# A change to a kernel

A Trainium2 kernel in raw Bass. Each change is traced through the code before it is run; then its result is given, and at the end why.

## The inputs

From the reference program:

~~~python
D_MODEL = 1024
BATCH = 1
SEQ = 1024
DEPTH = 1
DEC_BATCH = 8
DEC_SEQ = 8
PAST_LEN = 4096
PAGE_SIZE = 128
N_META = 16
N_HEADS = 8
QK_NOPE = 64
QK_ROPE = 32
QK_HEAD = QK_NOPE + QK_ROPE
V_HEAD = D_MODEL // N_HEADS
Q_LORA = 3 * D_MODEL // 8
KV_LORA = D_MODEL // 4
POOL_WIDTH = D_MODEL // 2
POOL_WINDOWS = (2, 4, 8, 16)
POOL_GROUPS = len(POOL_WINDOWS)
POOL_GROUP_WIDTH = POOL_WIDTH // POOL_GROUPS
POOL_GROUP_OUT = D_MODEL // POOL_GROUPS
POOL_STATE = max(POOL_WINDOWS) - 1
D_FF = 4 * D_MODEL
ROPE_BASE = 10000.0
EPS = 1e-6
Q_BLOCK = 128
SCALE = QK_HEAD ** -0.5
IN_WIDTHS = (POOL_WIDTH, Q_LORA, KV_LORA, QK_ROPE, 2 * D_MODEL)
D_IN = sum(IN_WIDTHS)
IN_SPLITS = tuple(int(s) for s in np.cumsum(IN_WIDTHS)[:-1])
kernel_name = "hybrid_pool_mla_decoder_step"
_drawn_inputs = setup_inputs
def setup_inputs(seed: int = 0) -> dict:
    key = jax.random.key(seed)
    ks = jax.random.split(key, 26)
    n_pages = PAST_LEN // PAGE_SIZE
    n_used = DEC_BATCH * n_pages
    n_phys = n_used + n_used // 4
    f32 = jnp.float32
    def nrm(k, shape, scale):
        return jax.random.normal(k, shape, f32) * scale
    def gain(k, n):
        return 1.0 + 0.1 * jax.random.normal(k, (n,), f32)
    page_table = jax.random.permutation(ks[5], n_phys)[:n_used].reshape(DEC_BATCH, n_pages).astype(jnp.int32)
    return {
        "x_prompt": nrm(ks[0], (BATCH, SEQ, D_MODEL), 1.0),
        "x_sample": nrm(ks[1], (DEC_BATCH, DEC_SEQ, D_MODEL), 1.0),
        "cache_kv_latent": nrm(ks[2], (n_phys, PAGE_SIZE, KV_LORA), 1.0),
        "cache_k_rope": nrm(ks[3], (n_phys, PAGE_SIZE, QK_ROPE), 1.0),
        "state_pool": nrm(ks[4], (DEC_BATCH, POOL_STATE, POOL_WIDTH), 1.0),
        "page_table": page_table,
        "meta_tokens": nrm(ks[6], (N_META, D_MODEL), 1.0),
        "g_attn": gain(ks[7], D_MODEL),
        "w_in": nrm(ks[8], (D_MODEL, D_IN), D_MODEL ** -0.5),
        "g_q_lat": gain(ks[9], Q_LORA),
        "w_uq": nrm(ks[10], (Q_LORA, N_HEADS * QK_HEAD), Q_LORA ** -0.5),
        "g_kv_lat": gain(ks[11], KV_LORA),
        "g_qn_nope": gain(ks[12], QK_NOPE),
        "g_qn_rope": gain(ks[13], QK_ROPE // 2),
        "w_uk": nrm(ks[14], (KV_LORA, N_HEADS, QK_NOPE), KV_LORA ** -0.5),
        "g_kn_nope": gain(ks[15], QK_NOPE),
        "g_kn_rope": gain(ks[16], QK_ROPE // 2),
        "w_uv": nrm(ks[17], (KV_LORA, N_HEADS, V_HEAD), KV_LORA ** -0.5),
        "w_pool_map": nrm(ks[18], (POOL_GROUPS, POOL_GROUP_WIDTH, POOL_GROUP_OUT), POOL_GROUP_WIDTH ** -0.5),
        "pool_scale": gain(ks[19], D_MODEL),
        "w_o": nrm(ks[20], (D_MODEL, D_MODEL), D_MODEL ** -0.5),
        "g_mlp": gain(ks[21], D_MODEL),
        "w_ff1": nrm(ks[22], (D_MODEL, D_FF), D_MODEL ** -0.5),
        "w_ff2": nrm(ks[23], (D_FF, D_MODEL), D_FF ** -0.5),
    }
def setup_inputs(seed=0):
    import zlib
    import numpy as np
    out = dict(_drawn_inputs(seed))
    spreads = {}
    factors = {'cache_kv_latent': 4.093,
     'cache_k_rope': 7.526,
     'g_q_lat': 8.0,
     'g_qn_nope': 8.0,
     'g_qn_rope': 8.0,
     'g_kn_nope': 8.0,
     'g_kn_rope': 8.0}
    for name, (base, spread) in spreads.items():
        noise = np.random.default_rng([zlib.crc32(name.encode()), seed]).standard_normal(out[name].shape)
        drawn = base * np.exp(spread * noise) if base else spread * noise
        out[name] = __import__('jax').numpy.asarray(drawn.astype(out[name].dtype))
    for name, factor in factors.items():
        out[name] = (out[name] * factor).astype(out[name].dtype)
    return out
~~~

## The kernel

This version passes the check below. Parts that the changes do not touch are left out, as marked.

~~~python
from contextlib import ExitStack
import numpy as np
import concourse.bass as bass
from concourse import mybir
from concourse.alu_op_type import AluOpType as ALU
ACT = mybir.ActivationFunctionType
F32 = mybir.dt.float32
F32R = mybir.dt.float32r
I32 = mybir.dt.int32
AX = mybir.AxisListType
RMAX = bass.bass_isa.ReduceOp.max
P = 128
D = 1024
KD = D // P
SEQ = 1024
META = 16
# ... lines 17 to 19 left out
TS = NSEQ * NNEW
# ... lines 21 to 45 left out
TOK = SEQ + TS
TOKM = TOK + META
# ... lines 48 to 83 left out
def prompt_tiles(nc):
    T = {}
    with ExitStack() as ctx:
        def sb(name, shape, dt=F32):
            T[name] = ctx.enter_context(nc.sbuf_tensor("pa_" + name, list(shape), dt))
        NK = TP // P + 1
        wide = [min(P * (t + 2), TP) for t in range(SEQ // P)]
        sb("v", [P, 2, 2, NK, 2 * VH], F32R)
        for name, n in (("qh1", SEQ), ("ql1", SEQ), ("kh1", TP), ("kl1", TP)):
            sb(name, [QK, n], F32R)
        for name in ("w_h1", "w_l1"):
            sb(name, [P, 2, 2 * VH], F32R)
        sb("prob0", [P, sum(wide[:4])])
        sb("prob1", [P, sum(wide[4:])])
        sb("mixed", [P, 2, 512])
        sb("gm", [P, 2, 2, 512])
        sb("room", [P, 80])
        for name, n in (("qh0", SEQ), ("ql0", SEQ), ("kh0", TP), ("kl0", TP)):
            sb(name, [QK, n], F32R)
        sb("raw_k", [QK, TP])
        sb("late", [P, P])
        for name in ("ntop", "den", "rden"):
            sb(name, [P, 4])
        sb("room1", [P, 68])
        for name in ("ph", "pl"):
            sb(name, [P, 4, 512], F32R)
        sb("ident_r", [P, P], F32R)
        sb("late_r", [P, P], F32R)
        sb("raw_q", [QK, SEQ])
        sb("w_raw", [P, 2, 2 * VH])
        for name in ("w_h0", "w_l0"):
            sb(name, [P, 2, 2 * VH], F32R)
    return T
def load_head(nc, Q, T, E, h):
    nc.sync.dma_start(T["raw_q"][:], Q[0][:, h, TS + META:TS + TP]).then_inc(E["raw_in"][0], 16)
    nc.sync.dma_start(T["raw_k"][:], Q[1][:, h, TS:TS + TP]).then_inc(E["raw_in"][1], 16)
def load_values(nc, A, T, E, p):
    cols = A["w_uv"].rearrange("(k p) h d -> p k (h d)", p=P)[:, :, 2 * VH * p:2 * VH * (p + 1)]
    nc.sync.dma_start(T["w_raw"][:], cols).then_inc(E["w_in"], 16)
def front(nc, A, C, ps, tiles, xh, xl, cTh, cTl, Q, G, y, block, T, E):
    N = len(tiles)
    WR = 5
    PAIRS = KD - 2
# ... lines 127 to 133 stand in the diff
    with ExitStack() as ctx:
        sb, sem = allocator(nc, ctx)
        base = ctx.enter_context(ExitStack())
        early, _sem = allocator(nc, base)
        wlh, wll = early("fr_wlh", [P, KD, LAT], F32R), early("fr_wll", [P, KD, LAT], F32R)
        w_uq = early("fr_w_uq", [P, 3, H * QK])
        w_ukh, w_ukl = early("fr_w_ukh", [P, 2, H * NOPE], F32R), early("fr_w_ukl", [P, 2, H * NOPE], F32R)
        qk, ckr = early("fr_qk", [P, 2, 2, H, QK]), early("fr_ckr", [P, 2, KV + ROPE])
        out_qk = early("fr_out_qk", [P, 2, H, P])
        xn = early("fr_xn", [P, D])
        hsq = early("fr_hsq", [P, 2 * H * QK])
        x = early("fr_x", [P, 2, D])
        lat = early("fr_lat", [P, LAT])
        base.close()
        wh, wl = sb("m_wh", [P, 2, KD, P], F32R), sb("m_wl", [P, 2, KD, P], F32R)
# ... lines 149 to 164 stand in the diff
        gate, uT = sb("gate", [P, 2, 2, TOK]), sb("uT", [P, 4, TS])
        raw = sb("m_raw", [P, 2, KD, P])
        x2, = under(("x2", [P, HK, P], F32))
        prev, _room3 = sb("prev", [NSEQ * STATE, POOL]), sb("room3", [P, LAT - POOL])
        pscale = sb("pscale", [P, KD])
        wraw = [out_qk[:].rearrange("p b h n -> p (b h n)")[:, LAT * k:LAT * (k + 1)] for k in range(3)]
        wraw += [qk[:, 0].rearrange("p a h d -> p (a h d)")[:, LAT * k:LAT * (k + 1)] for k in range(2)]
        w_uk = qk[:, 1].rearrange("p a h d -> p (a h d)")[:, 0:2 * H * NOPE].rearrange("p (k n) -> p k n", k=2)
        junk = hsq
        lat_bank = lambda i: 4 if i == 1 else 2
        t4h, = under(("t4h", SUM, F32R))
        r12, = under(("r12", SUM, F32))
        qln = sb("fr_qln", [P, QL])
        rt = sb("fr_rt", [P, 2, H, ROPE])
        krt = sb("fr_krt", [P, 2, ROPE])
        qlT = sb("fr_qlT", [P, 3, P])
        st = sb("fr_st", [P, N, 96])
        one = sb("fr_one", [P, 2])
        gq = sb("gq_col", [QK, 2])
        x_in = [sem(f"fr_x_in{i}") for i in range(2)]
        w_in = [sem(f"fr_w_in{i}") for i in range(WR)]
        uq_in = sem("fr_uq_in")
        gain_in, table_in, gq_in = sem("fr_gain_in"), sem("fr_table_in"), sem("fr_gq_in")
        zeroed, ident_done, gains_done, one_done = sem("ident_zeroed"), sem("ident_done"), sem("gains_done"), sem("one_done")
        wh_done, wl_done = sem("fr_wh_done"), sem("fr_wl_done")
        out_done = [sem(f"fr_out{i}") for i in range(2)]
        qk_out = [sem("fr_q_out"), sem("fr_k_out")]
        names = ("ssx", "vx", "sx", "rx", "xnd", "xtp", "xth", "xtl", "latp", "latc", "ss2", "v2", "s2", "r2",
                 "latn", "ropek", "ctp", "qltc", "cth", "ctc", "ukh", "ukl", "qkp", "qkc", "ropet", "roped", "sq", "ssh", "vh", "sh",
                 "rh", "norm", "qtp", "ktp", "qtc", "ktc")
        s = {k: sem("fr_" + k) for k in names}
        mw_in = [sem(f"m_w{i}") for i in range(2)]
        prev_in, map_in = sem("m_prev_in"), sem("m_map_in")
        M = {k: sem("m_" + k) for k in ("wh", "wl", "proj", "uc", "prevp", "prevc", "pool_d", "chain",
                                        "poolp", "tailp", "tailc", "tailo", "thigh", "tlow", "comb", "taken", "u")}
        M["sig"], M["gp"], kept, pages_in = E["sig"], E["gp"], E["kept"], E["pages_in"]
        w_all = A["w_in"].rearrange("(k p) n -> p k n", p=P)
        w_lat = A["w_in"][:, POOL:POOL + LAT].rearrange("(k p) n -> p k n", p=P)
        x_need = [sum(16 * len(t[0]) for t in tiles[i % 2:i + 1:2]) for i in range(N)]
        out_need = [sum(32 * len(t[5]) for t in tiles[i % 2:i + 1:2]) for i in range(N)]
        def wait_past(eng, semaphore, value):
            if value > 0:
                eng.wait_ge(semaphore, value)
        def four(ap, r):
            return ap.rearrange("p (a b) -> p a b", b=P)[:, :, 0:r]
        slot_h, slot_l = ([w[:, i // 2, HK * (i % 2):HK * (i % 2 + 1), :] for i in range(4)] for w in (wh, wl))
        part = lambda chunk, half: raw[:, chunk, HK * half:HK * (half + 1), :]
        g0, g1, g2 = (slice(lo, hi) for lo, hi in groups)
        b_of = lambda half, cols: [x[:, HK * half:HK * (half + 1), cols] for x in (xh, xl)]
        unit_of = lambda q, n: 8 + UNITS * q + n
        LINKS = 20
        pool_of = lambda q, name: 8 * q + 1 + ("x1", "x2", "S2", "S1", "x1 again", "x2 again", "S3", "S4").index(name)
# ... lines 217 to 274 left out
        def _(pool):
# ... lines 276 to 301 left out
            def keep(j):
                pool.wait_ge(M["sig"], 2 * j + 2)
# ... lines 304 to 308 left out
            def first_sums(q):
                for i in range(2):
                    pool.wait_ge(mw_in[i], 16 * (5 + q))
                nc.gpsimd.tensor_tensor(x1[:], part(1, 0), part(1, 1), ALU.add).then_inc(M["comb"], 1)
                pool.wait_ge(M["comb"], pool_of(q, "x1"))
                nc.gpsimd.tensor_tensor(x2[:], x1[:], part(0, 0), ALU.subtract).then_inc(M["comb"], 1)
                low_sum(q, "S2", 0, x2)
            def second_sums(q):
                low_sum(q, "S1", 2, x1)
                pool.wait_ge(M["comb"], pool_of(q, "S1"))
                nc.gpsimd.tensor_tensor(x1[:], part(0, 0), part(1, 0), ALU.subtract).then_inc(M["comb"], 1)
# ... lines 320 to 325 left out
            for q in range(PAIRS):
                low_sum(q, "S3", 0, x1)
# ... lines 328 to 345 left out
        def _(act):
# ... lines 347 to 377 left out
            def copy_lat(i):
                r, bank = tiles[i][1], lat_bank(i)
                act.wait_ge(s["latp"], i + 1)
                wait_past(act, s["ropek"], i)
                nc.scalar.activation(lat[0:r, 0:QL], ps[0:r, bank, 0:QL], ACT.Copy).then_inc(s["latc"], 1)
                nc.scalar.activation(lat[0:r, QL:LAT], ps[0:r, bank + 1, 0:LAT - QL], ACT.Copy).then_inc(s["latc"], 1)
# ... lines 384 to 421 left out
                act.wait_ge(mw_in[c % 2], 16 * (c // 2 + 1))
                if c >= 2:
                    act.wait_ge(M["proj"], c - 1)
                else:
                    act.wait_ge(s["latp"], N)
                nc.scalar.activation(wh[:, c % 2], raw[:, c % 2], ACT.Copy).then_inc(M["wh"], 1)
            def copy_channels(c):
                bk = banks[c % 2]
                act.wait_ge(M["proj"], c + 1)
                nc.scalar.activation(uP[:, c, META:META + 368], ps[:, bk[0], 0:368], ACT.Copy)
                nc.scalar.activation(uP[:, c, META + 368:META + 736], ps[:, bk[1], 0:368], ACT.Copy)
                nc.scalar.activation(uP[:, c, META + 736:TP], ps[:, bk[2], 0:SEQ - 736], ACT.Copy)
                nc.scalar.activation(uS[:, c, :, STATE:STATE + NNEW],
                                     ps[:, bk[2], SEQ - 736:TOK - 736].rearrange("p (b q) -> p b q", b=NSEQ), ACT.Copy)
                nc.scalar.activation(uT[:, c, :], ps[:, bk[2], SEQ - 736:TOK - 736], ACT.Copy)
                nc.scalar.activation(uP[:, c, 0:META], ps[:, bk[2], TOK - 736:TOKM - 736], ACT.Copy).then_inc(M["uc"], 1)
            def sigmoid(c):
                bk, j, which = banks[c % 2], (c - 4) // 2, c % 2
                act.wait_ge(M["proj"], c + 1)
                if c == 4:
                    act.wait_ge(qk_out[0], 16 * N)
                    act.wait_ge(qk_out[1], 16 * N)
                for b, (lo, hi) in enumerate(groups):
                    ins = nc.scalar.activation(gate[:, j % 2, which, lo:hi], ps[:, bk[b], 0:hi - lo], ACT.Sigmoid)
                ins.then_inc(M["sig"], 1)
            def sum_high(n, made, out, src):
                act.wait_ge(M["chain"], LINKS + made)
                nc.scalar.activation(out, src[:], ACT.Copy).then_inc(M["thigh"], 1)
            def block_high(q, name):
                src, slot, comb, unit = {
                    "S2": (x2[:], 0, "x2", 6 - UNITS), "S1": (x1[:], 2, "x1", 8 - UNITS), "A11": (part(0, 0), 1, "", 10 - UNITS),
                    "A21": (part(1, 0), 3, "", 0), "S3": (x1[:], 0, "x1 again", 1), "A12": (part(0, 1), 2, "", 3),
                    "A22": (part(1, 1), 1, "", 4), "S4": (x2[:], 3, "x2 again", 5)}[name]
                for i in range(2):
                    act.wait_ge(mw_in[i], 16 * (5 + q))
                if comb:
                    act.wait_ge(M["comb"], pool_of(q, comb))
                if q == 0 and unit < 0:
                    act.wait_ge(M["proj"], 8 if name == "S1" else 7)
                else:
                    act.wait_ge(M["proj"], unit_of(q, unit))
                nc.scalar.activation(slot_h[slot], src, ACT.Copy).then_inc(M["wh"], 1)
            def gate_pair(q):
# ... lines 465 to 471 stand in the diff
                block_high(q, "S3")
                block_high(q, "A12")
                block_high(q, "A22")
                if q == 0:
                    act.wait_ge(M["tlow"], 3)
                    sum_high(4, 10, t4h[:], r21)
                block_high(q, "S4")
                if q == PAIRS - 1:
                    act.wait_ge(E["w_in"], 16)
                    nc.scalar.activation(T["w_h0"][:], T["w_raw"][:], ACT.Copy).then_inc(E["w_hi"], 1)
                    act.wait_ge(E["raw_in"][0], 16)
                    nc.scalar.activation(T["qh0"][:], T["raw_q"][:], ACT.Copy).then_inc(E["qk_hi"], 1)
# ... lines 484 to 492 stand in the diff
                    block_high(q + 1, "S2")
                    block_high(q + 1, "S1")
                act.wait_ge(M["u"], 5 * q + 4)
# ... lines 496 to 502 stand in the diff
                    block_high(q + 1, "A21")
                else:
# ... lines 505 to 511 stand in the diff
            copy_x(0)
            for k in range(WR):
                split_lat(k)
            square_x(1)
            split_lat(5)
            split_lat(6)
            copy_x(1)
            split_lat(7)
            copy_lat(0)
            square_lat(0)
            act.wait_ge(uq_in, 32)
            nc.scalar.activation(w_ukh[:], w_uk, ACT.Copy).then_inc(s["ukh"], 1)
            root_lat(0)
            square_x(2)
            copy_lat(1)
            copy_turned(0)
            copy_x(2)
            square_lat(1)
            root_lat(1)
            copy_turned(1)
            for g in range(2, N):
                copy_qk(g - 2)
                if g + 1 < N:
                    square_x(g + 1)
                square_qk(g - 2)
                copy_lat(g)
                square_lat(g)
                if g + 1 < N:
                    copy_x(g + 1)
                root_lat(g)
                copy_q(g - 2, 0)
                copy_turned(g)
                if g == N - 1:
                    copy_qk(N - 2)
                copy_q(g - 2, 1)
            split_chunk(0)
            square_qk(N - 2)
            copy_qk(N - 1)
            split_chunk(1)
            square_qk(N - 1)
            copy_q(N - 2, 0)
            copy_q(N - 2, 1)
# ... lines 554 to 562 left out
            for c in range(2, 8):
# ... lines 564 to 569 left out
                if c == 5:
                    sum_high(1, 3, t1h[:], r11)
                    sum_high(2, 5, t2h[:], r22)
# ... lines 573 to 580 left out
        def _(dve):
# ... lines 582 to 738 left out
            copy_k(N - 2, 0)
            copy_k(N - 2, 1)
            split_chunk(2)
            copy_k(N - 1, 0)
            copy_k(N - 1, 1)
            split_chunk(3)
            dve.wait_ge(s["qkp"], N)
            for g in range(4):
                dve.wait_ge(M["uc"], g + 1)
                if g == 0:
                    dve.wait_ge(M["prevc"], 1)
                window(uP[:, g, :], [tmp[:, 0, :], tmp[:, 1, :]], META, dT[:, g, 0:SEQ], g, TP)
                window(uS[:, g], [tmpS[:, 0], tmpS[:, 1]], STATE,
                       dT[:, g, SEQ:TOK].rearrange("p (b q) -> p b q", b=NSEQ), g, STATE + NNEW)
                if g < 2:
                    split_chunk(4 + g)
            for k in range(2):
                dve.wait_ge(M["tailp"], k + 1)
                r = (STATE, TS)[k]
                nc.vector.tensor_copy(tail[0:r, k, :], ps[0:r, k, :]).then_inc(M["tailc"], 1)
            dve.wait_ge(map_in, 16 * (1 + KD))
            def sums(out, start, terms):
                for x, op in terms:
                    nc.vector.tensor_tensor(out[:], start, x, op).then_inc(M["chain"], 1)
                    chain[0] += 1
                    dve.wait_ge(M["chain"], chain[0])
                    start = out[:]
            def sum_low(n, out, src, hi):
                dve.wait_ge(M["thigh"], n)
                nc.vector.tensor_tensor(out, src[:], f32(hi), ALU.subtract).then_inc(M["tlow"], 1)
            def block_low(q, name):
                slot, src = {"A11": (1, part(0, 0)), "A21": (3, part(1, 0)), "A12": (2, part(0, 1)),
                             "A22": (1, part(1, 1))}[name]
                dve.wait_ge(M["wh"], high_of(q, name))
                nc.vector.tensor_tensor(slot_l[slot], src, f32(slot_h[slot]), ALU.subtract).then_inc(M["wl"], 1)
            def gated_pool(j, n, b):
                lo, hi = groups[b]
                i = 3 * j + n
                dve.wait_ge(M["poolp"], i + 1)
                nc.vector.scalar_tensor_tensor(out=gate[:, j % 2, 0, lo:hi], in0=ps[:, i % 2, 0:hi - lo],
                                               scalar=pscale[:, j:j + 1], in1=gate[:, j % 2, 0, lo:hi],
                                               op0=ALU.mult, op1=ALU.mult).then_inc(M["gp"], 1)
            def union(q, out, left, bank, unit, before):
# ... lines 782 to 788 stand in the diff
            h22, l22 = (f32(x) for x in b_of(1, g1))
            split_chunk(6)
            sums(r11, h12, ((h11, ALU.subtract), (l12, ALU.add), (l11, ALU.subtract)))
            dve.wait_ge(M["sig"], 1)
            gated_pool(0, 0, 0)
            gated_pool(0, 1, 1)
            split_chunk(7)
            sums(r22, h22, ((r11[:], ALU.subtract), (l22, ALU.add)))
            sums(r12, h22, ((h12, ALU.subtract), (l22, ALU.add), (l12, ALU.subtract)))
            sum_low(1, t1l[:], r11, t1h[:])
            dve.wait_ge(M["tailo"], 16 * (2 + NSEQ))
            sums(r21, h21, ((r22[:], ALU.subtract), (l21, ALU.add)))
            gated_pool(0, 2, 2)
            sum_low(2, t2l[:], r22, t2h[:])
            block_low(0, "A11")
            for q in range(PAIRS):
                j = q + 2
                g = gate[:, j % 2]
                dve.wait_ge(M["taken"], taken_of(q, "copy"))
                union(q, g[:, 0, g1], g[:, 0, g1], 2, 2, 0)
                dve.wait_ge(M["sig"], 2 * j)
                gated_pool(j - 1, 0, 0)
                if q == 0:
                    block_low(0, "A21")
                    sum_low(3, xl[:, 0:HK, g1], r12, xh[:, 0:HK, g1])
                block_low(q, "A12")
                gated_pool(j - 1, 1, 1)
                block_low(q, "A22")
                if q == 0:
                    sum_low(4, t4l[:], r21, t4h[:])
                union(q, g[:, 1, g1], g[:, 0, g1], 5, 6, 1)
                gated_pool(j - 1, 2, 2)
                union(q, g[:, 1, g1], g[:, 1, g1], 4, 3, 2)
                if q == PAIRS - 1:
                    dve.wait_ge(E["qk_hi"], 2)
                    nc.vector.tensor_tensor(T["kl0"][:], T["raw_k"][:], f32(T["kh0"][:]), ALU.subtract).then_inc(E["k_lo"], 1)
                union(q, g[:, 1, g0], g[:, 0, g1], 5, 9, 0)
                if q + 1 < PAIRS:
                    block_low(q + 1, "A11")
                else:
                    dve.wait_ge(E["w_hi"], 1)
                    nc.vector.tensor_tensor(T["w_l0"][:], T["w_raw"][:], f32(T["w_h0"][:]), ALU.subtract).then_inc(E["w_lo"], 1)
                union(q, g[:, 0, g1], g[:, 0, g1], 4, 11 if q + 1 < PAIRS else 10, 0)
                if q + 1 < PAIRS:
                    block_low(q + 1, "A21")
            dve.wait_ge(M["taken"], taken_of(PAIRS - 1, "C11"))
            gated_pool(KD - 1, 0, 0)
            dve.wait_ge(M["taken"], taken_of(PAIRS - 1, "rest0"))
            gated_pool(KD - 1, 1, 2)
            dve.wait_ge(M["sig"], 2 * KD - 1)
            gated_pool(KD - 1, 2, 1)
        @block.tensor
        def _(pe):
            def turn_heads(i, half):
# ... lines 843 to 846 left out
                for a, bank, done, read in ((0, 0, "qtp", "qtc"), (1, 1, "ktp", "ktc")):
                    wait_past(pe, s[read], 2 * i + half)
                    for h in range(4 * half, 4 * half + 4):
                        last = nc.tensor.transpose(ps[0:QK, bank, (h % 4) * P:(h % 4) * P + r],
# ... lines 851 to 899 left out
                wait_past(pe, s["ctc"], i)
                for k in range(3):
                    last = nc.tensor.transpose(ps[:, 7, k * P:k * P + r], qln[0:r, k * P:(k + 1) * P],
                                               C["ident"][0:r, 0:r])
                last.then_inc(s["ctp"], 1)
                for k in range(2):
                    last = nc.tensor.transpose(ps[:, 2, k * P:k * P + r], ckr[0:r, i % 2, k * P:(k + 1) * P],
                                               C["ident"][0:r, 0:r])
                last.then_inc(s["ctp"], 1)
            def project(c):
                bk = banks[c % 2]
                pe.wait_ge(M["wl"], c + 1)
                if c >= 2:
                    if c - 2 < 4:
                        pe.wait_ge(M["uc"], c - 1)
                    else:
                        pe.wait_ge(M["sig"], c - 5)
                elif c == 0:
                    pe.wait_ge(s["ctc"], N)
                    pe.wait_ge(s["qltc"], N)
                else:
                    pe.wait_ge(s["qkc"], 3 * N)
                gr = groups_m if c < 4 else groups
                for k in range(KD):
                    for w, x, first in ((wh, xh, True), (wh, xl, False), (wl, xh, False)):
                        for b, (lo, hi) in enumerate(gr):
                            last = nc.tensor.matmul(ps[:, bk[b], 0:hi - lo], w[:, c % 2, k, :], x[:, k, lo:hi],
                                                    start=k == 0 and first, stop=k == KD - 1 and w is wl)
                last.then_inc(M["proj"], 1)
            def unit(bank, slot, xs, width, start, stop):
                for k in range(HK):
                    out = ps[:, bank, 0:width]
                    for n, (w, x) in enumerate(((slot_h[slot], xs[0]), (slot_h[slot], xs[1]), (slot_l[slot], xs[0]))):
                        last = nc.tensor.matmul(out, w[:, k, :], x[:, k, :], start=start and k == 0 and n == 0,
                                                stop=stop and k == HK - 1 and n == 2, skip_group_check=True)
                last.then_inc(M["proj"], 1)
            def gate_pair(q):
                b11, b21, b22, t3 = b_of(0, g0), b_of(1, g0), b_of(1, g1), b_of(0, g1)
                rest = [b_of(0, g2), b_of(1, g2)]
                j, lows = q + 2, 8 + 4 * q
                pe.wait_ge(M["comb"], pool_of(q, "S2"))
                if q == 0:
                    pe.wait_ge(M["tlow"], 2)
# ... lines 943 to 991 stand in the diff
                if i >= 2:
                    pe.wait_ge(M["gp"], i - 1)
                nc.tensor.matmul(ps[:, i % 2, 0:hi - lo], wpm[:, j // 2, (j % 2) * P:(j % 2 + 1) * P],
                                 dT[:, j // 2, lo:hi], start=True, stop=True).then_inc(M["poolp"], 1)
            pe.wait_ge(ident_done, 1)
            turn_x(0)
            pe.wait_ge(s["xtl"], 2)
            for k in range(KD):
                if k == 6:
                    turn_x(1)
                pe.wait_ge(wl_done, k + 1)
                latent(0, k, 0)
                last = latent(0, k, 1)
            last.then_inc(s["latp"], 1)
            latents(1)
            turn_latents(0)
            turn_x(2)
            queries_and_keys(0)
            turn_latents(1)
            for g in range(2, N):
                latents(g)
                if g + 1 < N:
                    turn_x(g + 1)
                queries_and_keys(g - 1)
                turn_heads(g - 2, 0)
                turn_latents(g)
                turn_heads(g - 2, 1)
            queries_and_keys(N - 1)
            project(0)
            turn_heads(N - 2, 0)
            turn_heads(N - 2, 1)
            project(1)
            turn_heads(N - 1, 0)
            turn_heads(N - 1, 1)
            project(2)
            pe.wait_ge(prev_in, 16)
            pe.wait_ge(s["qtc"], 2 * N)
            for g in range(4):
                last = nc.tensor.transpose(ps[:, 0, g * 120:(g + 1) * 120], prev[:, g * P:(g + 1) * P],
                                           C["ident"][0:120, 0:120])
            last.then_inc(M["prevp"], 1)
            project(3)
# ... lines 1034 to 1056 left out
            pe.wait_ge(M["taken"], taken_of(PAIRS - 1, "rest0"))
            pe.wait_ge(M["u"], 5 * PAIRS)
        return (x_in + w_in + [uq_in, gain_in, table_in, gq_in, zeroed, ident_done, gains_done, one_done, wh_done, wl_done]
                + out_done + qk_out + [s[k] for k in names] + mw_in + [prev_in, map_in]
                + [M[k] for k in M if k not in ("sig", "gp")])
def prompt_attention(nc, A, C, ps, cTh, cTl, Q, G, m, B, arrived, c_rows, block, T, E, SA, front_sems):
    NK = TP // P + 1
    QC = 512
    NT = QC // P
# ... lines 1066 to 1072 left out
    def order_of(qc):
        rest = [kt for kt in range(NK) if P * kt - META < QC * (qc + 1)]
        head = [rest.pop(0)]
        while rest:
            head.append(rest.pop(-1))
            if rest:
                head.append(rest.pop(0))
# ... lines 1080 to 1119 left out
    last_in = lambda bank, n: max(i for i in range(n) if bank_of[i] == bank)
    for n in range(N):
        free = [5, 6] if any(m - 2 <= n <= m + 1 for m in long_tiles.values()) else [4, 5, 6]
        bank_of.append(min(free, key=lambda bank: last_in(bank, n) if bank in bank_of else -1))
    with ExitStack() as ctx:
# ... lines 1125 to 1170 left out
        def _(pool):
# ... lines 1172 to 1210 left out
            pool.wait_ge(arrived["groups"][0], 16 * 2 * GP)
# ... lines 1212 to 1214 left out
        def _(sp):
# ... lines 1216 to 1226 left out
            for u in range(len(units)):
# ... lines 1228 to 1250 left out
                if 3 <= u < 3 + EARLY:
                    k = u - 3
                    load_pages(nc, A, C, B["c_early"][:, k], B["kr_ring"][:, k], arrived["groups"][k], k)
# ... lines 1254 to 1416 left out
        def _(pe):
# ... lines 1418 to 1465 left out
            def samples_latents():
                pe.wait_ge(arrived["groups"][0], 16 * 2 * GP)
# ... lines 1468 to 1483 left out
            pe.wait_ge(E["sig"], 2 * H)
            for n in range(N + 3):
# ... lines 1486 to 1491 left out
                if n < N:
# ... lines 1493 to 1497 left out
                    bank = bank_of[n]
                    if bank in bank_of[:n]:
                        pe.wait_ge(S["lo"], last_in(bank, n) + 1)
                    over = [s for s in long_tiles if long_tiles[s] <= n]
                    if bank == 4 and over:
                        pe.wait_ge(S["exp"], max(over) + 1)
                    if kind == "weights":
                        pe.wait_ge(arrived["uk"], 16)
                        for c in range(2):
                            for rc in range(2):
                                last = nc.tensor.transpose(ps[0:NOPE, bank, c * KV + rc * P:c * KV + (rc + 1) * P],
                                                           w_uk[:, rc, (2 * i + c) * NOPE:(2 * i + c + 1) * NOPE], C["ident"][:])
                    elif kind == "value":
# ... lines 1511 to 1513 left out
                        for rc in range(2):
                            last = three_pass(nc, ps[0:keys_of[i], bank, 0:2 * VH], cTh[:, rc, r], cTl[:, rc, r],
                                              w_h[p % 2][:, rc, :], w_l[p % 2][:, rc, :], rc == 0, rc == 1)
                    else:
# ... lines 1518 to 1522 left out
                        for t in range(max(NT * qc, i - 1), NT * qc + NT):
                            last = nc.tensor.transpose(ps[0:keys_of[i], bank, P * (t % NT):P * (t % NT) + P],
# ... lines 1525 to 1639 left out
def sample_attention(nc, A, C, ps, B, arrived, block, S, prompt, prompt_sems):
# ... lines 1641 to 1644 left out
    with ExitStack() as ctx:
# ... lines 1646 to 1655 left out
        group_in = arrived["groups"]
# ... lines 1657 to 2048 left out
def tail(nc, A, C, ps, W, B, m_rows, G, x_tiles, results, block, SA):
# ... lines 2050 to 2055 left out
    NT = 9
    HK = KD // 2
    G0, G1, G2 = slice(0, 384), slice(384, 768), slice(768, TOK)
    W3 = TOK - 768
    HQ = H * NNEW
    groups = [(0, (0, 1, 2)), (384, (3, 4, 5)), (768, (6, 7, 8))]
    width = [384, 384, TOK - 768]
    pieces = [[(t, hf) for t in g for hf in range(2)] for g in ((0, 1, 2), (3, 4, 5), (8, 6, 7))]
    tiles = [(t, P) for t in range(8)] + [(8, TS)]
    with ExitStack() as ctx:
# ... lines 2066 to 2071 left out
        def rows_under(name):
            with ExitStack() as place:
                return place.enter_context(nc.sbuf_tensor(name, [P, HK, 384], F32))
        t1h = sb("f_t1h", [P, HK, 384], F32R)
        r11 = rows_under("f_r11")
        t1l, t2h = sb("f_t1l", [P, HK, 384], F32R), sb("f_t2h", [P, HK, 384], F32R)
        r22 = rows_under("f_r22")
        t2l = sb("f_t2l", [P, HK, 384], F32R)
        r12 = rows_under("f_r12")
        t4h = sb("f_t4h", [P, HK, 384], F32R)
        with ExitStack() as place:
            dh = place.enter_context(nc.sbuf_tensor("f_dh", [P, HK, P], F32R))
        x1 = sb("f_x1", [P, HK, P])
        raw1 = sb("f_raw1", [P, KD, FB])
        _room0 = sb("t_room0", [P, 128])
        mh = sb("mh", [P, KD, TOK], F32R)
# ... lines 2088 to 2090 left out
        ml = sb("ml", [P, KD, TOK], F32R)
# ... lines 2092 to 2096 left out
        r21 = rows_under("f_r21")
        t4l = sb("f_t4l", [P, HK, 384], F32R)
# ... lines 2099 to 2138 left out
        def _(sp):
# ... lines 2140 to 2155 left out
            for w in range(2):
                sp.dma_start(gs[:, w], G[:, :, w, SEQ:TOK].rearrange("j p n -> p j n")).then_inc(gates_in, 16)
# ... lines 2158 to 2206 left out
        def turned(t, half):
            bank = 6 if t == NT - 1 else 2 * (t % 2)
            return ps[:, bank + half, :].rearrange("p (a b) -> p a b", b=P)[:, :, 0:tiles[t][1]]
        def columns(x, t, half):
            return x[:, 4 * half:4 * half + 4, P * t:P * t + tiles[t][1]]
        def high(t):
            for half in range(2):
                nc.scalar.wait_ge(S["tp"], 2 * t + half + 1)
                if t < 6:
                    raw = ((r11, r21), (r12, r22))[t // 3][half]
# ... lines 2217 to 2233 left out
        def part(chunk, k_half):
            return raw1[:, HK * k_half:HK * (k_half + 1), P * chunk:P * (chunk + 1)]
        of = lambda k_half, cols: [x[:, HK * k_half:HK * (k_half + 1), cols] for x in (mh, ml)]
        def unit(bank, slot, xs, width, start, stop, done):
            for kk in range(HK):
                xk_h, xk_l = (x[:, kk, :] for x in xs)
                out = ps[:, bank, 0:width]
                for i, (w, x) in enumerate(((ring_h[slot], xk_h), (ring_h[slot], xk_l), (ring_l[slot], xk_h))):
                    last = nc.tensor.matmul(out, w[:, kk, :], x, start=start and kk == 0 and i == 0,
                                            stop=stop and kk == HK - 1 and i == 2, skip_group_check=True)
            last.then_inc(done, 1)
# ... lines 2245 to 2267 left out
        def pe_pair(pe, q, first=False):
            b11, b21, b22, t3 = of(0, G0), of(1, G0), of(1, G1), of(0, G1)
            t1, t2, t4 = (t1h, t1l), (t2h, t2l), (t4h, t4l)
            rest = [of(0, G2), of(1, G2)]
# ... lines 2272 to 2280 left out
            unit(0, 0, b11, 384, True, False, p1)
# ... lines 2282 to 2285 left out
            unit(1, 0, rest[0], W3, True, False, p1)
            pe.wait_ge(S["ringl_p"], q * 4 + 3)
            unit(3, 1, t3, 384, True, False, p1)
            pe.wait_ge(S["ringl"], q * 4 + 7)
            unit(0, 0, b21, 384, False, True, p1)
            unit(1, 0, rest[1], W3, False, True, p1)
# ... lines 2292 to 2294 left out
            unit(0, 2, rest[1], W3, True, False, p1)
            pe.wait_ge(S["ringl_p"], q * 4 + 4)
            unit(2, 1, b22, 384, False, True, p1)
            pe.wait_ge(S["ringl"], q * 4 + 8)
            unit(0, 0, rest[0], W3, False, True, p1)
            pe_second(pe, q + 1, S["zl"], q * 6 + 6, False)
        def pe_second(pe, g, lows, before, first):
            pe.wait_ge(S["w2l"], g + 1)
            for n in range(NGR):
                par = n % 2
                pe.wait_ge(lows, before + (3, 4, 6)[n])
                for i, (tile, half) in enumerate(pieces[n]):
                    p = 6 * n + i
                    bank = 4 + p % 4
# ... lines 2309 to 2315 left out
                    if tile < 8:
                        for a in range(2):
                            last = three_pass(nc, ps[:, bank, :], zh[:, par, a, tc:tc + P], zl[:, par, a, tc:tc + P],
                                              w2h[:, a, out], w2l[:, a, out], a == 0, a == 1)
                    else:
                        both = [zh[:, par, a, tc:tc + 2 * TS] for a in range(2)]
                        nc.tensor.matmul(ps[:, bank, :], both[0], w2h[:, 0, out], start=True, stop=False)
                        for a in range(2):
                            nc.tensor.matmul(ps[0:TS, bank, :], both[a][:, 0:TS], w2l[:, a, out], start=False, stop=False)
                        last = nc.tensor.matmul(ps[:, bank, :], both[1], w2h[:, 1, out], start=False, stop=True)
# ... lines 2326 to 2341 left out
        def high_sums(act, q, first=False):
# ... lines 2343 to 2347 left out
            ring_high(act, 2, x1[:])
# ... lines 2349 to 2359 left out
        def act_plain(act):
            def relu(n, out, bank, w):
                act.wait_ge(S["p1"], n)
                nc.scalar.activation(out[:, 0:w], ps[:, bank, 0:w], ACT.Relu).then_inc(S["relu"], 1)
# ... lines 2364 to 2371 left out
            sum_high(1, t1h[:], r11[:])
# ... lines 2373 to 2376 left out
            sum_high(3, t2h[:], r22[:])
# ... lines 2378 to 2383 left out
            sum_high(2, mh[:, 0:HK, G1], r12[:])
# ... lines 2385 to 2394 left out
            sum_high(4, t4h[:], r21[:])
        def relu(act, out, bank, w):
            nc.scalar.activation(out[:, 0:w], ps[:, bank, 0:w], ACT.Relu).then_inc(S["relu"], 1)
# ... lines 2398 to 2400 left out
        def act_pair(act, q, more=True):
# ... lines 2402 to 2408 left out
            ring_high(act, 1, x1[:])
# ... lines 2410 to 2435 left out
        def combine_first(pool, g, first=False):
# ... lines 2437 to 2439 left out
            nc.gpsimd.tensor_tensor(x1[:], part(1, 0), part(1, 1), ALU.add).then_inc(S["comb"], 5 if first else 1)
            pool.wait_ge(S["comb"], g * 4 + 5)
            nc.gpsimd.tensor_tensor(x2[:], x1[:], part(0, 0), ALU.subtract).then_inc(S["comb"], 1)
            ring_low_p(pool, 2, x1[:], g * 8 + 6)
            ring_low_p(pool, 1, x2[:], g * 8 + 7)
            pool.wait_ge(S["ringl_p"], g * 4 + 2)
            nc.gpsimd.tensor_tensor(x1[:], part(0, 0), part(1, 0), ALU.subtract).then_inc(S["comb"], 1)
            nc.gpsimd.tensor_tensor(x2[:], part(0, 1), x2[:], ALU.subtract).then_inc(S["comb"], 1)
        def pool_pair(pool, g):
            ring_low_p(pool, 1, x1[:], g * 8 + 8)
            ring_low_p(pool, 1, x2[:], g * 8 + 11)
            pool.wait_ge(S["ringl_p"], g * 4 + 4)
        def add(dve, g, p, more=True):
# ... lines 2453 to 2464 left out
        def dve_plain(dve):
# ... lines 2466 to 2482 left out
            sums(r12, r22, r12)
            raised(1, block_v, 384)
            dve.wait_ge(S["tsum"], 2)
            sums(r22, r22, r11)
# ... lines 2487 to 2489 left out
            sum_low(1, t1l[:], r11, t1h[:])
# ... lines 2491 to 2497 left out
            sums(r21, r21, r22)
            dve.wait_ge(S["tsum"], 4)
            sum_low(2, t2l[:], r22, t2h[:])
# ... lines 2501 to 2514 left out
            sum_low(3, ml[:, 0:HK, G1], r12, mh[:, 0:HK, G1])
# ... lines 2516 to 2520 left out
            sum_low(4, t4l[:], r21, t4h[:])
            for p in range(14, PIECES):
                add(dve, 0, p)
        def dve_pair(dve, q, more=True):
            g = q + 1
            def union(out, bank, left, n, made):
# ... lines 2527 to 2529 left out
                nc.vector.tensor_tensor(out[:], left, ps[:, bank, 0:384], ALU.add).then_inc(S["u"], 1)
# ... lines 2531 to 2589 left out
        def _(pe):
            def product(half, k, n):
                t, r = tiles[n % NT]
                bank = 4 + n % 4 if half else n % 8
                return three_pass(nc, ps[0:r, bank, :], mh[:, k, P * t:P * t + r], ml[:, k, P * t:P * t + r],
# ... lines 2595 to 2648 left out
        def _(act):
            act.wait_ge(SA["kn"], GP * NG)
            for i in range(2 * KD):
# ... lines 2652 to 2659 left out
                if i == KD:
                    act.wait_ge(S["m8"], 1)
                    nc.scalar.activation(mh[:, :, SEQ:TOK], m8[:], ACT.Copy).then_inc(S["mh8"], 1)
# ... lines 2663 to 2686 left out
        def _(dve):
            def add(n):
                half, (t, r) = n // NT, tiles[n % NT]
                bank = 4 + n % 4 if half else n % 8
                dve.wait_ge(S["p"], n + 1)
                part = h[t][0:r, 512 * half:512 * half + 512]
                nc.vector.tensor_tensor(part, part, ps[0:r, bank, :], ALU.add).then_inc(S["h"], 1)
# ... lines 2694 to 2720 left out
            nc.vector.tensor_tensor(ml[:, :, SEQ:TOK], m8[:], f32(mh[:, :, SEQ:TOK]), ALU.subtract).then_inc(S["ml8"], 1)
# ... lines 2722 to 2752 left out
def program(nc, A, y):
    with ExitStack() as whole:
        sb, sem = stage_allocator(nc, whole)
        ps = whole.enter_context(nc.psum_tensor("ps", [P, 8, 512], F32))
# ... lines 2757 to 2766 left out
        G = nc.dram_tensor("gated", (KD, P, 2, TOK), F32).ap()
# ... lines 2768 to 2778 left out
        arrived["groups"] = [sem(f"group_in{k}") for k in range(RING)]
        E = {k: sem("pa_" + k) for k in ("late0", "late", "w_in", "w_hi", "w_lo", "qk_hi", "k_lo", "q_lo")}
        E.update({k: sem("m_" + k) for k in ("sig", "gp")}, pages_in=sem("fr_pages_in"))
# ... lines 2782 to 2797 left out
        with ExitStack() as rest:
            sb, _sem = allocator(nc, rest)
# ... lines 2800 to 2830 left out
~~~

## The check

Each version is built for the chip and then run in the instruction-level simulator with its race detector on. The run must end, and the outputs must be finite and agree with the reference within bounds. A version can fail by a data race, a semaphore race, a deadlock, NaN or inf, wrong values, a read of memory that it has not written, or a refusal by the build. The simulator fills memory that was never written with NaN and refuses most reads of bytes that still belong to an earlier tile.

## Change 1, to the kernel above

~~~diff
--- before.py
+++ after.py
@@ -127,7 +127,7 @@
     UNITS = 11
     HK = KD // 2
     groups_m = [(368 * i, 368 * (i + 1)) for i in range(3)]
-    groups = [(0, 368), (368, 736), (736, TOK)]
+    groups = [(0, 384), (384, 768), (768, TOK)]
     banks = ((2, 3, 7), (4, 5, 6))
     cols = gate_chunks()
     NCH = len(cols)
@@ -149,16 +149,16 @@
         def under(*places):
             with ExitStack() as place:
                 return [place.enter_context(nc.sbuf_tensor("g_" + name, list(shape), dt)) for name, shape, dt in places]
-        SUM = [P, HK, 368]
+        SUM = [P, HK, 384]
         wpm, _room0 = sb("wpm", [P, 4, 256]), sb("room0", [P, KD * LAT - 5120])
         t1h, t1l, t2h = under(("t1h", SUM, F32R), ("t1l", SUM, F32R), ("t2h", SUM, F32R))
         _gap, r11 = under(("gap0", SUM, F32), ("r11", SUM, F32))
         uP, uS = sb("uP", [P, 4, TP]), sb("uS", [P, 4, NSEQ, STATE + NNEW])
         _room1 = sb("room1", [P, KD * LAT - 4 * TP - 4 * NSEQ * (STATE + NNEW)])
         dT = sb("dT", [P, 4, TOK])
-        t2l, _gap, x1, _gap, t4l = under(("t2l", SUM, F32R), ("gap1", [P, 88], F32), ("x1", [P, HK, P], F32),
-                                         ("gap2", [P, 104], F32), ("t4l", SUM, F32R))
-        r22, _gap, r21 = under(("r22", SUM, F32), ("gap3", [P, 704], F32), ("r21", SUM, F32))
+        t2l, _gap, x1, _gap, t4l = under(("t2l", SUM, F32R), ("gap1", [P, 24], F32), ("x1", [P, HK, P], F32),
+                                         ("gap2", [P, 40], F32), ("t4l", SUM, F32R))
+        r22, _gap, r21 = under(("r22", SUM, F32), ("gap3", [P, 576], F32), ("r21", SUM, F32))
         tmp, tmpS = sb("m_tmp", [P, 2, TP]), sb("m_tmpS", [P, 2, NSEQ, STATE + NNEW])
         tail = sb("tail", [P, 2, POOL])
         _room2 = sb("room2", [P, 4 * H * QK + 2 * (KV + ROPE) - 2 * TP - 2 * NSEQ * (STATE + NNEW) - 2 * POOL])
@@ -465,7 +465,7 @@
                 g = gate[:, q % 2]
                 act.wait_ge(kept[q % 2], 16 * (q // 2 + 1))
                 act.wait_ge(M["proj"], unit_of(q, 1))
-                nc.scalar.activation(g[:, 0, g1], ps[:, 3, 0:368], ACT.Copy).then_inc(M["taken"], 1)
+                nc.scalar.activation(g[:, 0, g1], ps[:, 3, 0:384], ACT.Copy).then_inc(M["taken"], 1)
                 if q == 0:
                     act.wait_ge(M["proj"], 8)
                     sum_high(3, 8, xh[:, 0:HK, g1], r12)
@@ -484,9 +484,9 @@
                     act.wait_ge(E["raw_in"][1], 16)
                     nc.scalar.activation(T["kh0"][:], T["raw_k"][:], ACT.Copy).then_inc(E["qk_hi"], 1)
                 act.wait_ge(M["proj"], unit_of(q, 7))
-                nc.scalar.activation(g[:, 0, g0], ps[:, 2, 0:368], ACT.Sigmoid).then_inc(M["taken"], 1)
+                nc.scalar.activation(g[:, 0, g0], ps[:, 2, 0:384], ACT.Sigmoid).then_inc(M["taken"], 1)
                 act.wait_ge(M["proj"], unit_of(q, 8))
-                nc.scalar.activation(g[:, 0, g2], ps[:, 6, 0:352], ACT.Sigmoid).then_inc(M["taken"], 1)
+                nc.scalar.activation(g[:, 0, g2], ps[:, 6, 0:320], ACT.Sigmoid).then_inc(M["taken"], 1)
                 act.wait_ge(M["u"], 5 * q + 3)
                 nc.scalar.activation(g[:, 1, g1], g[:, 1, g1], ACT.Sigmoid)
                 if q + 1 < PAIRS:
@@ -496,7 +496,7 @@
                 nc.scalar.activation(g[:, 1, g0], g[:, 1, g0], ACT.Sigmoid)
                 if q + 1 < PAIRS:
                     act.wait_ge(M["proj"], unit_of(q, 10))
-                    nc.scalar.activation(g[:, 1, g2], ps[:, 7, 0:352], ACT.Sigmoid).then_inc(M["taken"], 1)
+                    nc.scalar.activation(g[:, 1, g2], ps[:, 7, 0:320], ACT.Sigmoid).then_inc(M["taken"], 1)
                     block_high(q + 1, "A11")
                     act.wait_ge(M["u"], 5 * q + 5)
                     nc.scalar.activation(g[:, 0, g1], g[:, 0, g1], ACT.Sigmoid).then_inc(M["sig"], 2)
@@ -505,7 +505,7 @@
                     act.wait_ge(M["u"], 5 * q + 5)
                     nc.scalar.activation(g[:, 0, g1], g[:, 0, g1], ACT.Sigmoid).then_inc(M["sig"], 1)
                     act.wait_ge(M["proj"], unit_of(q, 11))
-                    nc.scalar.activation(g[:, 1, g2], ps[:, 7, 0:352], ACT.Sigmoid).then_inc(M["sig"], 1)
+                    nc.scalar.activation(g[:, 1, g2], ps[:, 7, 0:320], ACT.Sigmoid).then_inc(M["sig"], 1)
             act.wait_ge(one_done, 1)
             nc.scalar.activation(one[:, 1:2], one[:, 0:1], ACT.Sqrt)
             square_x(0)
@@ -782,7 +782,7 @@
                 dve.wait_ge(M["proj"], unit_of(q, unit))
                 if before:
                     dve.wait_ge(M["u"], 5 * q + before)
-                nc.vector.tensor_tensor(out, left, ps[:, bank, 0:368], ALU.add).then_inc(M["u"], 1)
+                nc.vector.tensor_tensor(out, left, ps[:, bank, 0:384], ALU.add).then_inc(M["u"], 1)
             h11, l11 = (f32(x) for x in b_of(0, g0))
             h12, l12 = (f32(x) for x in b_of(0, g1))
             h21, l21 = (f32(x) for x in b_of(1, g0))
@@ -943,49 +943,49 @@
                     pe.wait_ge(M["sig"], 3)
                 else:
                     pe.wait_ge(M["taken"], taken_of(q - 1, "copy"))
-                unit(3, 0, (t2h, t2l), 368, True, True)
+                unit(3, 0, (t2h, t2l), 384, True, True)
                 pe.wait_ge(M["wl"], lows + 1)
                 if q:
                     pe.wait_ge(M["taken"], taken_of(q - 1, "C11"))
-                unit(2, 1, b11, 368, True, False)
+                unit(2, 1, b11, 384, True, False)
                 pooled(j - 1, 0, 0)
                 pe.wait_ge(M["comb"], pool_of(q, "S1"))
                 if q == 0:
                     pe.wait_ge(M["sig"], 4)
                 else:
                     pe.wait_ge(M["u"], 5 * q)
-                unit(4, 2, (t1h, t1l), 368, True, False)
+                unit(4, 2, (t1h, t1l), 384, True, False)
                 if q:
                     pe.wait_ge(M["taken"], taken_of(q - 1, "rest0"))
-                unit(6, 1, rest[0], 352, True, False)
+                unit(6, 1, rest[0], 320, True, False)
                 pooled(j - 1, 1, 1)
                 pe.wait_ge(M["wl"], lows + 2)
                 if q:
                     pe.wait_ge(M["taken"], taken_of(q - 1, "rest1"))
-                unit(7, 3, rest[0], 352, True, False)
+                unit(7, 3, rest[0], 320, True, False)
                 pe.wait_ge(M["comb"], pool_of(q, "S3"))
                 if q == 0:
                     pe.wait_ge(M["tlow"], 3)
-                unit(5, 0, t3, 368, True, False)
+                unit(5, 0, t3, 384, True, False)
                 pooled(j - 1, 2, 2)
                 pe.wait_ge(M["wl"], lows + 3)
                 pe.wait_ge(M["u"], 5 * q + 1)
-                unit(2, 2, b21, 368, False, True)
-                unit(6, 2, rest[1], 352, False, True)
+                unit(2, 2, b21, 384, False, True)
+                unit(6, 2, rest[1], 320, False, True)
                 pe.wait_ge(M["wl"], lows + 4)
                 pe.wait_ge(M["u"], 5 * q + 2)
                 if q == 0:
                     pe.wait_ge(M["tlow"], 4)
-                unit(5, 1, (t4h, t4l), 368, False, True)
+                unit(5, 1, (t4h, t4l), 384, False, True)
                 if q + 1 < PAIRS:
-                    unit(7, 1, rest[1], 352, False, True)
+                    unit(7, 1, rest[1], 320, False, True)
                 pe.wait_ge(M["comb"], pool_of(q, "S4"))
                 pe.wait_ge(M["u"], 5 * q + 3)
-                unit(4, 3, b22, 368, False, True)
+                unit(4, 3, b22, 384, False, True)
                 if q == PAIRS - 1:
                     pooled(KD - 1, 0, 0)
                     pooled(KD - 1, 1, 2)
-                    unit(7, 1, rest[1], 352, False, True)
+                    unit(7, 1, rest[1], 320, False, True)
             def pooled(j, n, b):
                 lo, hi = groups[b]
                 i = 3 * j + n
~~~

### Trace

1. Hunks in order.
 - `groups` becomes 0–384, 384–768, 768–TOK; `groups_m` keeps 368.
 - `SUM` becomes [P, HK, 384], with gap1 88→24, gap2 104→40, gap3 704→576. This moves t1h, t1l, t2h, r11, t2l, r22, t4l, r21, t4h and r12.
 - `gate_pair` on ScalarE reads 384 columns of banks 3 and 2, and 320 columns of banks 6 and 7 (four hunks).
 - `union` on VectorE reads 384 columns.
 - TensorE `unit` widths change 368→384 and 352→320 on banks 2 to 7.
 - No semaphore line changes.

2. Widths. TOK = 1024 + 64 = 1088, so g2 = 768:1088 = 320 columns. `unit(6, 1, rest[0], 320, ...)` has x = `xh[:, HK*half:..., g2]` with 320 columns, and `g[:, 0, g2]` takes `ps[:, 6, 0:320]`. g0 and g1 are 384 each, so `union(q, g[:, 1, g0], g[:, 0, g1], 5, 9, 0)` still joins equal shapes. A PSUM bank holds 512 fp32, so 384 fits.

3. Does any 368 or 352 survive that should not? `copy_channels` uses 368, 736 and `SEQ - 736`. It serves c < 4, where `gr = groups_m if c < 4 else groups`, and `groups_m` is unchanged. For c = 4..7 `sigmoid` loops over `groups` with `hi - lo`, like `project`. `pooled` and `gated_pool` both take `lo, hi = groups[b]`. All eleven units in TensorE's `gate_pair` are converted. The last pair's `unit(7, 1, rest[1], 320, ...)` agrees with the final `ps[:, 7, 0:320]`.

4. Start/stop coverage. Bank 2: `unit(2,1,b11,384,True,False)` then `unit(2,2,b21,384,False,True)`. Bank 6: 320 then 320. Bank 5: t3 384 then t4 384. Bank 4: t1 384 then b22 384. Bank 7: 320 then 320. No continuation is wider than its opener.

5. Addresses in floats from the front's base, with LAT = 672 and KD*LAT = 5376. wh + wl take 0–4096, wpm runs to 5120, and room0 (256) to 5376. With SUM = 4*384 = 1536: t1h 5376–6912, t1l 6912–8448, t2h 8448–9984. r11 after gap0 is 6912–8448, exactly t1l, so `sum_low(1, t1l[:], r11, t1h[:])` stays an exact in-place operation.

6. What lies under them? uP (4160) is 5376–9536 and uS (736) is 9536–10272. t2h used to end at 9792 and now covers 192 more floats of uS. Its writer is `sum_high(2, 5, t2h[:], r22)`, waiting for `M["chain"]` at LINKS + 5. The VectorE increments past LINKS come from `sums`, after the eight `window` calls over uP and uS. r11 is written on that same path. The wider cover meets only consumed values.

7. Third region. dT is 10752–15104. t2l is 15104–16640, gap1 to 16664, x1 16664–17176, gap2 to 17216, t4l 17216–18752. Old: t2l to 16576, +88 = 16664, x1 in the same place, +104 = 17280, +1472 = 18752. r22 is 15104–16640, +576 = 17216, r21 17216–18752 = t4l. Could the Pool's x1 now touch r22 or r21? 16640 < 16664 and 17176 < 17216, so no. The gaps of 96 and 160 bytes are multiples of 32, as 352 and 416 were.

8. r21 now starts 64 floats earlier, inside tmpS (17184–17552) and ahead of tail (17552–18576). Before `sums(r21, ...)` stands `dve.wait_ge(M["tailo"], 16 * (2 + NSEQ))`, and tmpS is scratch for the windows, already finished. t2l and r22 gain bytes only of tmp.

9. t4h/r12 start at 26088 (after pscale) and run to 27624, formerly 27560. Under them are qln, rt, krt and qlT (1344 floats), then st from 27432. Cover of st grows from 128 to 192 floats: tile 0, and now all 96 columns of tile 1. Does anyone still need tile 1's statistics? r12 is first written after `project(3)`'s results are windowed. Tile 1's heads were finished in the g loop, and VectorE passed `dve.wait_ge(s["qkp"], N)` and `copy_k(N - 1, 1)`. one and gq lie beyond st, untouched.

10. Of the attention tiles in T, qh0, kh0, kl0, w_h0 and w_l0 are written during the last pair. T offsets: qh0 23040, ql0 24064, kh0 25088, kl0 26128, raw_k 27168, ph 28432, raw_q 32784, w_raw 33808, w_h0 34320, w_l0 34832. T's base is not printed. If T begins where xh and xl begin (2*8*1104 = 17664 lower, assuming width TOKM), qh0 lands on 5376, an exact match with t1h.

11. On that map, does growth create a new overlapping pair? raw_k 9504–10544 meets t2h (old end 9792, new 9984): same pair. kh0 7424–8464 meets t1l and t2h, both before and after. raw_q and w_raw (15120–16656) meet t2l, as before. w_h0 16656–17168 meets x1 only. w_l0 17168–17680 meets the end of x1, as before, and t4l from 17216, formerly from 17280. Each is an old pair, so an ordering sound for one is sound for the other. Checks: w_l0 is written after `union(..., 5, 9, 0)` waits for unit 9, the t4 reader. qh0 and kh0 are written after S4's `unit_of(q, 5)`, beyond t1's unit 3 and t2's unit 1. The DMA waits for raw_k, raw_q and w_raw are left out.

12. In-place xh. `sum_high(3, 8, xh[:, 0:HK, g1], r12)` overwrites columns 384–768 after `M["proj"]` reaches 8, when every full projection has read xh. Units on b11 and b21 read 0–384 and rest reads 768–1088, disjoint. h12 and l12 were read by `sums` earlier on VectorE; the chain count 8 precedes the write.

13. Gate columns. For q = 0, `gated_pool(1, n, n)` reads what `sigmoid` wrote with the same `groups`. A middle pair reads columns split by the same g0, g1, g2. In the last pair `gated_pool(KD-1, 1, 2)` waits for "rest0", whose sigmoid covers 768–1088, and `pooled(KD-1, 1, 2)` fills 320 columns. Pair counts and increments stay 5 for u, so no wait changes.

14. Weighing. Every width has its partner and footprints keep their ends except t4h, which grows 64 floats into st. The riskiest new accesses are r12/t4h over st's tile 1, closed by VectorE's progress past `dve.wait_ge(s["qkp"], N)`, and t2h's larger share of uS, closed by the LINKS + 5 wait. Remaining risk is the hidden placement of T and page buffers. The forecast is that the version passes.

Verdict before the run: it passes the check (chance of passing: 88 in 100).

### Result

The version passed the check. It also gave the right result on a Trainium2 chip.

## Why change 1 passed

A near version read memory that it had not written, or went out of bounds:

~~~text
RuntimeError: Attempt to read data for sbuf tensor gate (id: 132) accessed memory that's potentially conflicting with
  - g_r21 (line 151, 
~~~

From that version to this one:

~~~diff
--- before.py
+++ after.py
@@ -158,6 +158,6 @@
         dT = sb("dT", [P, 4, TOK])
         t2l, _gap, x1, _gap, t4l = under(("t2l", SUM, F32R), ("gap1", [P, 24], F32), ("x1", [P, HK, P], F32),
-                                         ("gap2", [P, 64], F32), ("t4l", SUM, F32R))
-        r22, _gap, r21 = under(("r22", SUM, F32), ("gap3", [P, 600], F32), ("r21", SUM, F32))
+                                         ("gap2", [P, 40], F32), ("t4l", SUM, F32R))
+        r22, _gap, r21 = under(("r22", SUM, F32), ("gap3", [P, 576], F32), ("r21", SUM, F32))
         tmp, tmpS = sb("m_tmp", [P, 2, TP]), sb("m_tmpS", [P, 2, NSEQ, STATE + NNEW])
         tail = sb("tail", [P, 2, POOL])
~~~

The easiest place to break is the upper end of `t4l` and `r21`. In fp32 words per partition from the front's base, `dT` ends at 15104. Then `tmp`, `tmpS`, `tail` and `_room2` take 2080 + 368 + 1024 + 176 words, so `gate` starts at 18752.

This version places `t4l` by 1536 + 24 + 512 + 40 and `r21` by 1536 + 576. Both run from 17216 to 18752 and stop exactly at `gate`. The deciding lines are `("gap2", [P, 40], F32)` and `("gap3", [P, 576], F32)`.

The near version has 64 and 600. Both tiles then run from 17240 to 18776 and cover `gate[:, 0, 0, 0:24]`. That matches its message, a read of `gate` conflicting with `g_r21`. The message does not name the reading instruction; likely it is a read of chunk 0's gates after `sums(r21, ...)`, such as their store to DRAM.

The rule, that most reads of bytes which another tile has taken over are refused, comes from the stated check and the message; the addresses come from the code. Damage on a chip by the near version was not run.

The trace in hindsight. The forecast was right. Step 7 decided it: its end of 18752 for `t4l` and `r21` recounts correctly, though it never works out that `gate` begins there. Step 1 is false in "This moves t1h, t1l, t2h, r11, t2l, r22": `t1h`, `t2l`, `r22`, `t4h` and `r12` keep their starts and only grow. Step 14 is false in "footprints keep their ends except t4h": `t1h` ends at 6912 instead of 6848, `t2h` at 9984 instead of 9792, `t2l` and `r22` at 16640 instead of 16576. Steps 10 and 11 rested on a guessed base for T and on left-out DMA waits; the pass shows no conflict there in that run.

To carry over. When tiles laid by hand over other buffers grow, add up each one's end, gaps included, and compare it with the start of the next live buffer; also check that tiles meant to share bytes still start together.
